# A change to a kernel

A Trainium2 kernel in raw Bass. Each change is traced through the code before it is run; then its result is given, and at the end why.

## The inputs

From the reference program:

~~~python
D_MODEL = 1024
BATCH = 1
SEQ = 256
DEPTH = 2
MIX_WIDTH = D_MODEL
HEAD_DIM = 64
ATTN_WIDTH = D_MODEL // 2
N_Q_HEADS = ATTN_WIDTH // HEAD_DIM
N_KV_HEADS = N_Q_HEADS // 4
KV_WIDTH = N_KV_HEADS * HEAD_DIM
WINDOW = 128
BLOCK = 128
ROPE_THETA = 500000.0
ROPE_DIM = HEAD_DIM // 4
CONV_WIDTH = D_MODEL // 4
CONV_K = 3
POOL_WIDTH = D_MODEL // 4
POOL_WINDOWS = (2, 4, 8, 16)
POOL_GROUP = POOL_WIDTH // len(POOL_WINDOWS)
IN_WIDTH = ATTN_WIDTH + 2 * KV_WIDTH + 3 * CONV_WIDTH + POOL_WIDTH
IN_SPLITS = (ATTN_WIDTH,
             ATTN_WIDTH + KV_WIDTH,
             ATTN_WIDTH + 2 * KV_WIDTH,
             ATTN_WIDTH + 2 * KV_WIDTH + CONV_WIDTH,
             ATTN_WIDTH + 2 * KV_WIDTH + 2 * CONV_WIDTH,
             ATTN_WIDTH + 2 * KV_WIDTH + 3 * CONV_WIDTH)
PEER_HEADS = 8
PEER_NKEYS = 128
PEER_EXPERTS = PEER_NKEYS * PEER_NKEYS
PEER_QDIM = 256
PEER_TOPK = 16
PEER_CHUNK = 128
EPS = 1e-6
MASK_VALUE = -1e30
RMS_EPS = 1e-6
Q_BLOCK = 128
def setup_inputs(seed=0):
    out = dict(first_inputs(seed))
    for name, value in second_inputs(seed + 1).items():
        if name != "x":
            out[name + "_2"] = value
    return out
def setup_inputs(seed=0):
    import zlib
    import numpy as np
    out = dict(_drawn_inputs(seed))
    spreads = {}
    factors = {'norm1_g': 3.192,
     'norm2_g': 20.043,
     'q_norm_g': 8.0,
     'k_norm_g': 8.0,
     'attn_sink': 8.0,
     'mla_q_norm_2': 5.907,
     'mla_kv_norm_2': 2.963,
     'pool_scale': 2.942,
     'rel_bias_2': 3.349,
     'norm_mix_post_2': 6.021,
     'norm_mlp_pre_2': 5.667,
     'norm_mlp_post_2': 6.268,
     'diff_lambda_2': 6.849,
     'diff_subln_2': 8.0}
    for name, (base, spread) in spreads.items():
        noise = np.random.default_rng([zlib.crc32(name.encode()), seed]).standard_normal(out[name].shape)
        drawn = base * np.exp(spread * noise) if base else spread * noise
        out[name] = __import__('jax').numpy.asarray(drawn.astype(out[name].dtype))
    for name, factor in factors.items():
        out[name] = (out[name] * factor).astype(out[name].dtype)
    return out
~~~

## The kernel

This version passes the check below. Parts that the changes do not touch are left out, as marked.

~~~python
from contextlib import ExitStack
import numpy as np
import concourse.bass as bass
from concourse import mybir
F32 = mybir.dt.float32
F32R = mybir.dt.float32r
I32 = mybir.dt.int32
U32 = mybir.dt.uint32
ALU = mybir.AluOpType
ACT = mybir.ActivationFunctionType
X = mybir.AxisListType.X
P = 128
D = 1024
S = 256
T = S // P
KD = D // P
# ... lines 17 to 22 left out
PH, PK = 8, 16
NKEYS = 128
PLACES = 2
HALVES = ((0, 0), (0, 1), (1, 0))
# ... lines 27 to 32 stand in the diff
LQ = NOPE + ROPE2
QR, KVR = 256, 128
# ... lines 35 to 44 left out
ROUND_MAGIC = 1.5 * 2 ** 23
# ... lines 46 to 48 left out
class Ring:
    def __init__(self, full, free, uses, per_full=1):
        self.full, self.free, self.per_full = full, free, per_full
        self.at, self.per, self.base, self.nth = {}, {}, {}, {}
# ... lines 53 to 62 left out
    def buf(self, block, name):
        return self.at[block, name]
# ... lines 65 to 68 left out
    def free_at(self, block, l, name):
        return self.free[self.buf(block, name)], self.count(block, l, name)
    def full_at(self, block, l, name, more=0):
        return self.full[self.buf(block, name)], (self.count(block, l, name) + more) * self.per_full
    def emptied_at(self, block, l, name):
        return self.free[self.buf(block, name)], self.count(block, l, name) + 1
    def full_sem(self, block, name):
        return self.full[self.buf(block, name)]
    def free_sem(self, block, name):
        return self.free[self.buf(block, name)]
class Signal:
    def __init__(self, sem, a=0, b=0, step=1, primed=0):
        self.sem, self.step, self.primed = sem, step, primed
        self.per = {"a": a, "b": b}
        self.base = {"a": 0, "b": DEPTH * a}
    def at(self, block, l, k):
        return self.sem, (self.base[block] + l * self.per[block] + k) * self.step + self.primed
    def two_before(self, block, l, k):
        return self.sem, self.base[block] + l * self.per[block] + k
class Region:
    def __init__(self, tensor, start=0):
        self.t, self.at = tensor, start
    def take(self, *shape):
        n = int(np.prod(shape))
        v = self.t[:, self.at:self.at + n]
        self.at += n
        if len(shape) == 2:
            v = v.rearrange("p (a b) -> p a b", a=shape[0])
        elif len(shape) == 3:
            v = v.rearrange("p (a b c) -> p a b c", a=shape[0], b=shape[1])
        elif len(shape) == 4:
            v = v.rearrange("p (a b c d) -> p a b c d", a=shape[0], b=shape[1], c=shape[2])
        return v
def spread(ap, axis, n):
    v = ap.unsqueeze(axis)
    shape = list(v.shape)
    shape[axis] = n
    return v.broadcast_to(shape)
SLABS_A = [f"in{i}" for i in range(4)] + ["out0", "out1"] + [f"wq{i}" for i in range(4)]
SLABS = {
# ... lines 109 to 137 left out
PACK_AT = {}
# ... lines 139 to 158 left out
def two_blocks(nc, io, out):
    ctx = ExitStack()
    with ctx:
        def sem(name):
            return ctx.enter_context(nc.semaphore(name))
        def sb(name, shape, dt=F32):
            return ctx.enter_context(nc.sbuf_tensor(name, shape, dt))
        acc = ctx.enter_context(nc.psum_tensor("acc", [P, 2, 4, S], F32))
        prob_ps = ctx.enter_context(nc.psum_tensor("prob_ps", [P, 2, 512], F32))
        turn_ps = ctx.enter_context(nc.psum_tensor("turn_ps", [P, 2, 512], F32))
        gate_ps = acc[:].rearrange("p b n s -> p b (n s)")
        y_ps = acc[:].rearrange("p b (n x) s -> p b n (x s)", n=2)
        slabs = Ring([sem("slab_full0"), sem("slab_full1")], [None, None], SLABS, per_full=32)
        accs = Ring([sem("acc_full0"), sem("acc_full1")], [sem("acc_free0"), sem("acc_free1")], ACCS)
        turns = Ring([sem("turn_full0"), sem("turn_full1")], [sem("turn_free0"), sem("turn_free1")], TURNS)
        probs = Ring([sem("prob_full0"), sem("prob_full1")], [sem("prob_free0"), sem("prob_free1")], PROBS)
        consts_in = sem("consts_in")
# ... lines 176 to 179 left out
        piece_in = [sem(f"piece_in{p}") for p in range(4)]
        bias_row_in = sem("bias_row_in")
        ada_used, ada_sum = sem("ada_used"), sem("ada_sum")
        ada_out, ada_kept = sem("ada_out"), sem("ada_kept")
        htr_hi = Signal(sem("htr_hi"), a=1)
# ... lines 185 to 192 left out
        post_gains = Signal(sem("post_gains"), b=3, step=16)
        up_weights = Signal(sem("up_weights"), b=4, step=16)
# ... lines 195 to 198 left out
        pre_gain = Signal(sem("pre_gain"), b=1, step=16)
# ... lines 200 to 206 left out
        sink_exp = Signal(sem("sink_exp"), a=4, b=0)
        conv_ready = Signal(sem("conv_ready"), a=1, b=0)
# ... lines 209 to 216 stand in the diff
        act_rows = Signal(sem("act_rows"), a=S // TOKG)
        gates_full = Signal(sem("gates_full"), a=S // TOKG, primed=2)
# ... lines 219 to 225 left out
        u_in = [Signal(sem(f"u_in{q}"), a=NKEYS // PLACES, step=16) for q in range(PLACES)]
        v_in = [Signal(sem(f"v_in{q}"), a=NKEYS // PLACES, step=16) for q in range(PLACES)]
# ... lines 228 to 242 left out
        t5_out = sem("t5_out")
        t5_skew = sem("t5_skew")
# ... lines 245 to 249 left out
        passed = {e: sem(f"passed_{e}") for e in ("sp", "pe", "dve", "pool")}
        x = sb("x", [P, T, D])
        ident = sb("ident", [P, P])
        iota = sb("iota", [P, P])
        small = sb("small", [P, 1024])
        with ExitStack() as first:
            arena, slab, hT = (first.enter_context(nc.sbuf_tensor(n, shape, F32)) for n, shape in
                               (("arena", [P, ARENA]), ("slab", [P, 2, 4096]), ("hT", [P, KD, S])))
        with ExitStack() as second:
            def half(name, shape, dt=F32R):
                return second.enter_context(nc.sbuf_tensor(name, shape, dt))
            half("beside_gates", [P, NKEYS * S + D + 2 * S], F32)
            hTr = half("hTr", [P, 2, KD, S])
# ... lines 263 to 267 left out
        expert_v = slab[:, 0, 2 * D:4 * D].rearrange("p (q d) -> p q d", q=PLACES)
        sr = Region(small)
# ... lines 270 to 275 stand in the diff
        rden = sr.take(2, 4)
        mx = sr.take(4)
        nm = sr.take(2, 4)
        esink = sr.take(2, 4)
        sinks = sr.take(8)
        dsum = sr.take(16)
# ... lines 282 to 290 left out
        ang, turnsN, redu, absr = sr.take(48), sr.take(48), sr.take(48), sr.take(48)
        turn_keys = sr.take(3, STEP * TOKG)
        second_keys = sr.take(STEP * TOKG)
# ... lines 294 to 299 stand in the diff
        hn = ra.take(T, D)
        z = ra.take(T, D)
# ... lines 302 to 330 left out
        rb = Region(arena, 8192 + 2048)
        scores = rb.take(T, 16, NKEYS)
        pqT = rb.take(2, 4, S)
# ... lines 334 to 346 stand in the diff
        gate2 = rc.take(D)
        ga = rc.take(2, S)
        cbc = rc.take(KD, P)
        keys0, keysT = rc.take(2, P), rc.take(2, P)
        ada_acc = rc.take(2, 512)
        bias_row = rc.take(512)
# ... lines 353 to 365 left out
        bias = rd.take(8, T, S)
# ... lines 367 to 392 left out
        with ExitStack() as third:
            def place(name, *shape, dt=F32R):
                return third.enter_context(nc.sbuf_tensor(name, [P, *shape], dt))
# ... lines 396 to 415 left out
        skewed = r5.take(8, T, S)
# ... lines 417 to 422 left out
        t5_dram = nc.dram_tensor("t5_rows", [8, 512], F32).ap()
# ... lines 424 to 468 left out
            sp.sem_inc(passed["sp"], 1)
# ... lines 470 to 472 left out
        def packed(block, l, name, n=4096, k=None, width=512):
            src = io[f"pack_{block}"][l][:, PACK_AT[block][name]:PACK_AT[block][name] + n]
# ... lines 475 to 478 left out
            src = src.rearrange("p (k n) -> p k n", k=k)
            return [(dst[:, a:a + k // 2], src[:, a:a + k // 2]) for a in (0, k // 2)]
        def ada_piece_in(sp, pieces, row, l, i, p, s):
# ... lines 482 to 484 left out
                    sp.sem_inc(passed["sp"], 1)
# ... lines 486 to 489 left out
            first = i * 4096 + 1024 * p
            cols = slice(first, first + 1024) if isinstance(i, int) else bass.ds(first, 1024)
            sp.dma_start(pieces[:, p], io["pack_a"][l][:, cols].rearrange("p (k n) -> p k n", k=2))\
                .then_inc(piece_in[p], 16)
        def slabs_a(sp, l):
            if l == 0:
                sp.dma_start(cT, io["c_turned"]).then_inc(c_in, 16)
            for i, name in enumerate(SLABS["a"][l]):
# ... lines 498 to 503 left out
                if l == 0:
                    if name == "ada3":
                        sp.dma_start(x[:], io["x"][0].rearrange("(t p) d -> p t d", p=P)).then_inc(x_in, 16)
                        at = PACK_AT["a"]["ada0"]
                        for h in range(2):
# ... lines 509 to 515 stand in the diff
            v = io["peer_v"][l].rearrange("(n p) d -> n p d", p=P)
            sp.wait_ge(*accs.full_at("a", l, "wq2"))
            sp.sem_inc(passed["sp"], 1)
# ... lines 519 to 521 left out
            def next_u(i, q):
                sp.wait_ge(*ut_dve.at("a", l, i - 1))
                sp.sem_inc(passed["sp"], 1)
                sp.dma_start(expert_u[:, q], u[i]).then_inc(u_in[q].sem, 16)
            def next_v(i, q):
                sp.wait_ge(*v_lo.at("a", l, i - 1))
                sp.sem_inc(passed["sp"], 1)
# ... lines 529 to 546 left out
                        sp.sem_inc(passed["sp"], 1)
# ... lines 548 to 562 left out
        def mlp_raw(name, where=slab):
            ks = KD if name.startswith("up") else 4
            v = where[:, slabs.buf("b", name), :]
            return lambda h: v[:, 2048 * h:2048 * h + 2048].rearrange("p (k n) -> p k n", k=ks)
        def mlp_source(name, l):
            src = io["pack_b"][l][:, PACK_AT["b"][name]:PACK_AT["b"][name] + 4096]
# ... lines 569 to 594 left out
                    sp.sem_inc(passed["sp"], 1)
# ... lines 596 to 629 left out
                sp.sem_inc(passed["sp"], 1)
# ... lines 631 to 636 left out
        def _(pe):
# ... lines 638 to 643 left out
            def w8(block, name):
                v = slab_at(name, block).rearrange("p (k n) -> p k n", k=KD)
                return lambda k, a=0, n=512: v[:, k, a:a + n]
# ... lines 647 to 654 left out
            def columns_T(dst, w, lhs, a):
                for k in range(KD):
                    ins = pe.matmul(dst, w(k, a, P), lhs[:, k, :], start=(k == 0), stop=(k == KD - 1))
                return ins
            def gemm_T(block, l, use):
                w = w8(block, use)
                pe.wait_ge(*slabs.full_at(block, l, use))
                pe.wait_ge(*accs.free_at(block, l, use))
                for j in range(4):
                    ins = columns_T(acc[:, accs.buf(block, use), j, :], w, hT, j * P)
                ins.then_inc(accs.full_sem(block, use), 1)
# ... lines 666 to 754 left out
            for l in range(DEPTH):
                def ada_added(s, dst):
                    pe.wait_ge(ada_sum, s + 1)
                    pe.matmul(dst, ones, ada_acc[:, s % 2], start=True, stop=True).then_inc(ada_out, 1)
# ... lines 759 to 852 left out
                pe.wait_ge(*accs.emptied_at("a", l, "pool1"))
                gemm_nat("a", l, "out0", lhs=mixT)
                if l == 0:
                    pe.wait_ge(ada_kept, 4)
                    ada_added(5, prob_ps[:, 0])
                    ada_added(6, prob_ps[:, 1])
# ... lines 859 to 883 stand in the diff
                    pe.wait_ge(t5_skew, 16 * 16)
                    pe.wait_ge(t5_kept, 1)
                    for h in range(8):
                        if h >= 2:
                            pe.wait_ge(t5_done, h - 1)
                        pe.matmul(prob_ps[:, h % 2, :], flip, skewed[:, h].rearrange("p t s -> p (t s)"),
# ... lines 890 to 897 stand in the diff
                pe.wait_ge(*accs.emptied_at("a", l, "s2"))
                pe.wait_ge(*accs.emptied_at("a", l, "s3"))
# ... lines 900 to 911 left out
                pe.wait_ge(*accs.emptied_at("a", l, "s3"))
# ... lines 913 to 923 left out
                def combine(i, m, first=False, last=False):
                    pe.wait_ge(*wt_ready.at("a", l, i + 1))
                    pe.wait_ge(*v_lo.at("a", l, i + 1))
                    for t in range(T):
                        for k, (wh, vh) in enumerate(HALVES):
                            for n in range(2):
                                ins = pe.matmul(y_ps[:, t, n, :], wtr[:, m % 2, wh, t * P:t * P + P],
                                                vr[:, vh, n * 512:n * 512 + 512],
                                                start=first and k == 0, stop=last and k == 2)
                    if last:
                        ins.then_inc(y_full.sem, 1)
# ... lines 935 to 940 stand in the diff
                activations(2, 2)
                combine(1, 1)
                def four(first):
# ... lines 944 to 968 left out
            for l in range(DEPTH):
# ... lines 970 to 1096 left out
                for j in range(8):
                    pe.wait_ge(*u_ready.at("b", l, j + 1))
                    for n in range(GC):
# ... lines 1100 to 1108 left out
                        if j == 7:
                            ins.then_inc(accs.full_sem("b", f"dn{n}"), 1)
# ... lines 1111 to 1115 left out
        def keep_turned(eng, block, l, use, dst, rows=P, n=512):
            eng.wait_ge(*turns.full_at(block, l, use))
            src = turn_ps[0:rows, turns.buf(block, use), 0:n]
            if len(dst.shape) == 3:
                src = src.rearrange("p (k s) -> p k s", k=dst.shape[1])
            copy(eng, dst, src).then_inc(turns.free_sem(block, use), 1)
        def copy(eng, dst, src):
            return eng.copy(dst, src) if eng is nc.scalar else eng.tensor_copy(dst, src)
        def keep_probs(eng, block, l, g, i):
            use = f"pt{g}_{i}"
# ... lines 1126 to 1162 stand in the diff
            def load(sem, dst, src):
                act.dma_start(dst, src).then_inc(sem, 16)
            def wide(row, n):
                return row.unsqueeze(0).broadcast_to([P, n])
            def keep_acc(block, l, use, *pairs):
                act.wait_ge(*accs.full_at(block, l, use))
                for dst, src in pairs[:-1]:
                    act.copy(dst, src)
                act.copy(*pairs[-1]).then_inc(accs.free_sem(block, use), 1)
            def nat(block, use, n=512):
                return acc_nat(accs.buf(block, use), n)
            def whole(block, use):
                return acc[:, accs.buf(block, use)]
# ... lines 1176 to 1193 left out
            act.wait_ge(c_in, 16)
            act.activation(csg, cT, ACT.Exp, scale=-1.0).then_inc(c_exp, 1)
# ... lines 1196 to 1202 stand in the diff
            def small_params(l):
                pr = params.sem
                load(pr, qg, wide(io["q_norm_g"][l], HD))
# ... lines 1206 to 1218 left out
            def ada_copied(s, dst, src):
                act.wait_ge(ada_out, s)
                act.copy(dst, src).then_inc(ada_kept, 1)
            for l in range(DEPTH):
# ... lines 1223 to 1255 left out
                for g in range(4):
                    keep_probs(act, "a", l, g, 0)
                    if g + 2 < 4:
                        act.wait_ge(*turns.full_at("a", l, f"pv{g}"))
# ... lines 1260 to 1264 left out
                if l == 0:
                    for s in (5, 6):
                        ada_copied(s, mod_flat[:, 512 * ADA_ORDER[s]:512 * ADA_ORDER[s] + 512], prob_ps[:, (s - 1) % 2])
                for n in range(GC):
                    x_squares((l, f"x{n}"), [(x[:, t, 512 * n:512 * n + 512], sq[:, n, t:t + 1]) for t in range(T)],
# ... lines 1270 to 1311 stand in the diff
                    act.wait_ge(t5_saved, 16)
# ... lines 1313 to 1320 left out
                def gates_out(n, j):
                    act.wait_ge(*gates_full.at("a", l, n + 1))
                    src = gate_ps[:, j % 2, :].rearrange("p (q e) -> p e q", q=TOKG)
                    at = bass.ds(n * TOKG, TOKG) if not isinstance(n, int) else slice(n * TOKG, n * TOKG + TOKG)
                    act.copy(G[:, :, at], src).then_inc(gates_kept.sem, 1)
# ... lines 1326 to 1343 left out
                def u_high(i, m, place):
# ... lines 1345 to 1347 left out
                    act.copy(utr[:, m % 2, 0], expert_u[:, m % 2]).then_inc(ut_act.sem, 1)
                def gelu(i, m):
# ... lines 1350 to 1352 left out
                    act.activation(ga[:, m % 2, :], prob_ps[:, m % 2, 0:S], ACT.Gelu).then_inc(gelu_done.sem, 1)
                def v_high(i, m, place):
                    act.wait_ge(*v_in[m % 2].at("a", l, place + 1))
                    if not (isinstance(i, int) and i == 0):
                        act.wait_ge(*v_used.at("a", l, i))
                    act.copy(vr[:, 0], expert_v[:, m % 2]).then_inc(v_hi.sem, 1)
                u_high(0, 0, 0)
                act.wait_ge(*htr_lo.at("a", l, 1))
                for i in range(3):
                    u_high(i + 1, i + 1, (i + 1) // 2)
                    gelu(i, i)
# ... lines 1364 to 1369 left out
                if l == DEPTH - 1:
# ... lines 1371 to 1373 left out
                    load(pre_gain.sem, wpre, wide(io["norm_mix_pre_2"][0], D))
# ... lines 1375 to 1406 left out
            for l in range(DEPTH):
# ... lines 1408 to 1548 left out
                for g in range(4):
                    act.wait_ge(*turns.full_at("b", l, f"hm_{g}"))
                    act.copy(hm_r[0][:, 2 * g:2 * g + 2].rearrange("p k s -> p (k s)"),
                             turn_ps[:, turns.buf("b", f"hm_{g}"), :]).then_inc(hm_hi.sem, 1)
                for i in range(16):
                    if i < 15:
                        slab_high(i + 1)
                    if i < 8:
                        use = f"up{i}"
                        act.wait_ge(*accs.full_at("b", l, use))
                        if i >= 2:
                            act.wait_ge(*u_ready.at("b", l, i - 1))
                        act.activation(relu_b[:, i % 2], whole("b", use), ACT.Relu).then_inc(accs.free_sem("b", use), 1)
                for n in range(GC):
                    acc_squares(f"dn{n}", n)
        @block_.gpsimd
        def _(pool):
# ... lines 1566 to 1579 stand in the diff
                with nc.gpsimd.Fori(0, S // TOKG // STEP) as it:
                    nc.gpsimd.tensor_copy(second_keys, pairsT[:, 1, bass.ds(it * (STEP * TOKG), STEP * TOKG)])
                    nc.gpsimd.drain()
                    for j in range(STEP):
                        n = it * STEP + j
                        nc.gpsimd.wait_ge(*gates_full.two_before("a", l, n + 1))
                        nc.gpsimd.sem_inc(passed["pool"], 1)
# ... lines 1587 to 1596 left out
        def _(dve_):
# ... lines 1598 to 1648 left out
            def ada_first(s):
                for p in range(4):
                    if p == 0:
                        if s >= 3:
                            dve.wait_ge(ada_out, s - 2)
                        dve.wait_ge(bias_row_in, 16 * s)
                    ada_piece(s, p, start_pieces, ada_acc[:, s % 2], bias_row)
                dve.drain().then_inc(ada_sum, 1)
# ... lines 1657 to 1695 left out
            def attended(block, l, g):
# ... lines 1697 to 1699 left out
                src = turn_ps[:, turns.buf(block, use), :].rearrange("p (u e) -> p u e", u=4)[:, :, 0:dvw]
# ... lines 1701 to 1703 left out
                elif g < 4:
# ... lines 1705 to 1707 left out
                    dve.tensor_tensor(o4, src, spread(r, 2, dvw), ALU.mult).then_inc(turns.free_sem(block, use), 1)
# ... lines 1709 to 1715 left out
                src = src.rearrange("p (hh t) e -> p hh t e", hh=2)
                r = r.rearrange("p (hh t) -> p hh t", hh=2)
                for hh in range(2):
                    ins = dve.tensor_tensor(dst[:, hh], src[:, hh], spread(r[:, hh], 2, dvw), ALU.mult)
# ... lines 1720 to 1725 stand in the diff
            dve.drain()
            dve.reciprocal(csg, csg)
# ... lines 1728 to 1730 left out
            dve.tensor_copy(cbc, spread(cac, 2, P)).then_inc(c_ready, 1)
            def angles():
                dve.wait_ge(consts_in, 16 * N_CONSTS)
# ... lines 1734 to 1757 left out
            for l in range(DEPTH):
# ... lines 1759 to 1842 left out
                for n in range(GC):
                    use, cols = f"out{n}", slice(512 * n, 512 * n + 512)
                    if l == 0 and n == 0:
                        dve.wait_ge(ada_kept, 6)
                        dve.scalar_tensor_tensor(gain2, mod[:, 4], 1.0, gain2, ALU.add, ALU.mult)
                    dve.wait_ge(*accs.full_at("a", l, use))
                    dve.tensor_tensor(hn[:, :, cols], acc_nat(accs.buf("a", use)), spread(mod[:, 2, cols], 1, T), ALU.mult)\
                        .then_inc(accs.free_sem("a", use), 1)
# ... lines 1851 to 1856 left out
                modulated("a", l, 3, mod[:, 3])
                for g in (1, 3):
# ... lines 1859 to 1865 stand in the diff
                    dve.drain()
                    for s, v, i in rows:
                        dve.max_index(i[:, 0:8], v[:, 0:8], s)
                    dve.drain()
                    for s, v, i in rows:
                        dve.match_replace(s, v[:, 0:8], s, -3.4e38)
                    dve.drain()
                    for s, v, i in rows:
# ... lines 1874 to 1919 stand in the diff
                dve.drain()
                with dve.Fori(0, S // TOKG // STEP) as it:
                    dve.tensor_copy(turn_keys, pairsT[:, :, bass.ds(it * (STEP * TOKG), STEP * TOKG)])
# ... lines 1923 to 2168 left out
def constants():
# ... lines 2170 to 2181 left out
    large = 16 + (np.log(nf / np.float32(16)) / np.float32(np.log(64.0)) * np.float32(16)).astype(np.int32)
    bucket = np.where(n < 16, n, np.minimum(large, BUCKETS - 1))
# ... lines 2184 to 2189 stand in the diff
        "k_flip": np.ascontiguousarray(np.eye(P, dtype=np.float32)[::-1]),
        "k_iota": np.broadcast_to(np.arange(P, dtype=np.float32), (P, P)).copy(),
        "k_window": tiles(np.where(np.abs(rel) <= 128, 0.0, NEG)),
        "k_causal": tiles(np.where(rel >= 0, 0.0, NEG)),
# ... lines 2194 to 2200 stand in the diff
    return u.reshape(DEPTH, NKEYS, NKEYS, KD, P).transpose(0, 1, 4, 3, 2).reshape(DEPTH, NKEYS, P, D)
def pack_a(w):
    out = []
    for l in range(DEPTH):
        parts = []
        for name in PACKED["a"]:
            stem, i = name.rstrip("0123456789"), int(name[len(name.rstrip("0123456789")):])
            src = w[{"ada": "w_ada", "in": "w_in", "out": "w_out", "wq": "peer_wq"}[stem]][l]
            parts.append(folded(src[:, 512 * i:512 * i + 512]))
        out.append(np.concatenate(parts, axis=1))
# ... lines 2211 to 2233 left out
        out.append(np.concatenate(parts, axis=1))
# ... lines 2235 to 2237 left out
def kernel(**inputs):
# ... lines 2239 to 2241 left out
    arrays, io = {}, {}
# ... lines 2243 to 2248 left out
    for name, a in {**inputs, **constants()}.items():
        a = np.ascontiguousarray(a)
        arrays[f"in_{name}"] = a
        io[name] = nc.dram_tensor(f"in_{name}", a.shape, mybir.dt.from_np(a.dtype), kind="ExternalInput").ap()
# ... lines 2253 to 2256 left out
~~~

## The check

Each version is built for the chip and then run in the instruction-level simulator with its race detector on. The run must end, and the outputs must be finite and agree with the reference within bounds. A version can fail by a data race, a semaphore race, a deadlock, NaN or inf, wrong values, a read of memory that it has not written, or a refusal by the build. The simulator fills memory that was never written with NaN and refuses most reads of bytes that still belong to an earlier tile. The race detector takes semaphore waits and drains, with what follows from them, as order. Queue order serves between TensorE's matmuls and transposes, except in the row-tile case below; on another engine it does not order a compute instruction's write after an earlier compute instruction's read, whatever the distance. It also counts as data races, when nothing orders them, two engines on one PSUM bank and 32-partition quadrant, reads included; two matmuls from different row tiles of one tiling mode into one bank and quadrant; and two Pool instructions in which different Q7 cores both read or both write the same 16 partitions, the cores being counted from each operand's start partition. A wait on an engine's compute instruction covers its earlier compute instructions. Most reads of SBUF or PSUM bytes last written under another tensor's name are refused, padding included.

## Change 1, to the kernel above

~~~diff
--- before.py
+++ after.py
@@ -27,6 +27,9 @@
 TOKG = 8
 STEP = 4
 POOLQ = 4
+POOLH = 5
+CANDS = 64
+ROWS = ((0, 0, 16), (1, 16, 8), (2, 24, 8), (3, 32, 8), (4, 40, 4), (5, 44, 4), (6, 48, 4), (7, 52, 4))
 ACTQ = 2
 DH, MH, LH = 4, 4, 8
 NOPE, ROPE2, VD = 64, 32, 64
@@ -209,8 +212,12 @@
         mix_ready = Signal(sem("mix_ready"), a=1, b=4)
         top_ready = Signal(sem("top_ready"), a=1)
         top_exp = Signal(sem("top_exp"), a=1)
-        places_ready = Signal(sem("places_ready"), a=3)
-        picked = Signal(sem("picked"), a=3)
+        wq_half, pq_half = Signal(sem("wq_half"), a=4), Signal(sem("pq_half"), a=4)
+        s_half, sk_half = Signal(sem("s_half"), a=4), Signal(sem("sk_half"), a=4)
+        lists_ready = Signal(sem("lists_ready"), a=PH)
+        cand_ready = Signal(sem("cand_ready"), a=PH)
+        places_ready = Signal(sem("places_ready"), a=POOLH)
+        picked = Signal(sem("picked"), a=POOLH)
         pairs_ready = Signal(sem("pairs_ready"), a=2)
         gated_rows = Signal(sem("gated_rows"), a=S // TOKG)
         plain_rows = Signal(sem("plain_rows"), a=S // TOKG)
@@ -270,6 +277,7 @@
         var = sr.take(32)
         rstd = sr.take(32)
         neghalf, freqs = sr.take(32), sr.take(24)
+        row_at, row_part, col_part = sr.take(PK), sr.take(PK), sr.take(PK)
         cosA, sinA = sr.take(T, 8), sr.take(T, 8)
         cosB, sinB = sr.take(T, 16), sr.take(T, 16)
         den = sr.take(2, 4)
@@ -294,6 +302,7 @@
         act_keys = sr.take(STEP * TOKG)
         ones = sr.take(P)
         sq = sr.take(2, T)
+        lead, pool_lead = sr.take(T, PK + 1), sr.take(T, PK + 1)
         assert sr.at <= 1024
         G = Region(arena).take(NKEYS, S)
         ra = Region(arena)
@@ -334,13 +343,11 @@
         top_v = rb.take(T, 2 * PH, PK)
         top_i = rb.take(T, 2 * PH, PK)
         top_f = rb.take(T, 2 * PH, PK)
-        cand = rb.take(T, PH, PK * PK)
+        cand = rb.take(T, PH, CANDS)
         best = rb.take(T, PH, PK)
         best_p = rb.take(T, PH * PK)
-        best_h = rb.take(2, T, PH * PK)
-        best_hf = rb.take(2, T, PH * PK)
-        pick = rb.take(2 * T, 2 * PK * PK)
-        pool_pick = rb.take(2 * T, 2 * PK * PK)
+        pick, pool_pick = rb.take(T, PK * PK), rb.take(T, PK * PK)
+        pick_t, pool_t = rb.take(4 * T, PK), rb.take(4 * T, PK)
         pairs = rb.take(3, T, PH * PK)
         assert rb.at <= NKEYS * S, rb.at
         rc = Region(arena, NKEYS * S)
@@ -509,7 +516,14 @@
                             sp.dma_start(start_w[:, 4 * h:4 * h + 4],
                                          io["pack_a"][0][:, at + 2048 * h:at + 2048 * h + 2048]
                                          .rearrange("p (k n) -> p k n", k=4)).then_inc(start_slab, 16)
-                    for s in {"ada3": (0,), "in1": (1, 2), "in3": (3, 4), "out1": (5, 6, 7), "wq1": (8,)}.get(name, ()):
+                    if name == "wq3":
+                        sp.wait_ge(t5_out, 16)
+                        for h in range(8):
+                            for t in range(T):
+                                sp.dma_start(skewed[:, h, t, :],
+                                             bass.AP(t5_dram.tensor, h * 512 + (P if t == 0 else 0), [[1, P], [1, S]]))\
+                                    .then_inc(t5_skew, 16)
+                    for s in {"ada3": (0,), "in1": (1, 2), "in3": (3, 4), "out1": (5, 6, 7), "wq3": (8,)}.get(name, ()):
                         for p in range(4):
                             ada_piece_in(sp, start_pieces, bias_row, 0, ADA_ORDER[s], p, s)
             u = io["peer_u"][l]
@@ -859,25 +873,42 @@
                 gemm_nat("a", l, "out1", lhs=mixT)
                 turn_halves("a", l, "h2_", 3)
                 wait_turned("a", l, "h2_2", "h2_3", "keys")
-                def route(c):
-                    pe.wait_ge(*accs.emptied_at("a", l, f"wq{c}"))
-                    pe.wait_ge(*accs.free_at("a", l, f"s{c}"))
-                    b = accs.buf("a", f"s{c}")
+                def queries(h):
+                    c, odd = divmod(h, 2)
+                    use = f"wq{c}"
+                    if not odd:
+                        pe.wait_ge(*slabs.full_at("a", l, use))
+                    if not odd and c:
+                        pe.wait_ge(*pq_half.at("a", l, c))
+                    elif c or not odd:
+                        pe.wait_ge(*accs.free_at("a", l, use))
+                    for j in (2 * odd, 2 * odd + 1):
+                        ins = columns_T(acc[:, accs.buf("a", use), j, :], w8("a", use), hT, j * P)
+                    ins.then_inc(accs.full_sem("a", use) if odd else wq_half.sem, 1)
+                def route(h):
+                    c, odd = divmod(h, 2)
+                    use = f"s{c}"
+                    pe.wait_ge(*(accs.emptied_at("a", l, f"wq{c}") if odd else pq_half.at("a", l, c + 1)))
+                    if not odd and c:
+                        pe.wait_ge(*sk_half.at("a", l, c))
+                    elif c or not odd:
+                        pe.wait_ge(*accs.free_at("a", l, use))
                     for t in range(T):
-                        for j in range(4):
-                            ins = pe.matmul(acc[:, b, 2 * t + j // 2, (j % 2) * P:(j % 2) * P + P],
-                                            pqT[:, c % 2, j, t * P:t * P + P], keysT[:, j % 2, :],
+                        for f in range(2):
+                            ins = pe.matmul(acc[:, accs.buf("a", use), 2 * odd + t, f * P:f * P + P],
+                                            pqT[:, c % 2, 2 * odd + f, t * P:t * P + P], keysT[:, f, :],
                                             start=True, stop=True)
-                    ins.then_inc(accs.full_sem("a", f"s{c}"), 1)
-                for c in range(4):
-                    gemm_T("a", l, f"wq{c}")
-                    route(c)
-                    if l == 0 and c == 0:
+                    ins.then_inc(accs.full_sem("a", use) if odd else s_half.sem, 1)
+                queries(0)
+                for h in range(PH):
+                    if h + 1 < PH:
+                        queries(h + 1)
+                    route(h)
+                    if l == 0 and h == 1:
                         pe.wait_ge(ada_kept, 6)
                         ada_added(7, prob_ps[:, 0])
-                        ada_added(8, prob_ps[:, 1])
                         pe.wait_ge(t5_in, 64)
-                        pe.wait_ge(ada_kept, 8)
+                        pe.wait_ge(ada_kept, 7)
                         pe.matmul(prob_ps[0:8, 0, :], relb[0:BUCKETS, :], onehot[0:BUCKETS, :], start=True, stop=True)\
                             .then_inc(t5_row, 1)
                 if l == 0:
@@ -890,8 +921,18 @@
                                   start=True, stop=False)
                         pe.matmul(prob_ps[:, h % 2, :], ident[:], causal_a, start=False, stop=True).then_inc(t5_flip, 1)
                     pe.wait_ge(t5_done, 8)
+                    pe.wait_ge(bias_row_in, 16 * 8)
+                    pe.matmul(prob_ps[:, 0], ones, bias_row, start=True, stop=False)
+                    for p in range(4):
+                        pe.wait_ge(piece_in[p], 8 * 16 + 16)
+                        for k in range(2):
+                            ins = pe.matmul(prob_ps[:, 0], cbc[:, 2 * p + k, :], start_pieces[:, p, k],
+                                            start=False, stop=(p == 3 and k == 1))
+                        ins.then_inc(ada_used, 1)
+                    pe.drain().then_inc(ada_out, 1)
+                    pe.sem_inc(ada_sum, 1)
                 pe.wait_ge(*pairs_ready.at("a", l, 1))
-                pe.wait_ge(*picked.at("a", l, 3))
+                pe.wait_ge(*picked.at("a", l, POOLH))
                 turn("a", l, "pairs0", [pairs[:, i, t, :] for i in range(2) for t in range(T)])
                 pe.wait_ge(*pairs_ready.at("a", l, 2))
                 turn("a", l, "pairs1", [pairs[:, 2, t, :] for t in range(T)])
@@ -935,6 +976,8 @@
                     else:
                         ins.then_inc(v_used.sem, 1)
                 pe.wait_ge(*htr_lo.at("a", l, 1))
+                if l == 0:
+                    pe.wait_ge(ada_kept, 8)
                 activations(0, 0)
                 activations(1, 1)
                 combine(0, 0, first=True)
@@ -1126,37 +1169,42 @@
             eng.wait_ge(*probs.full_at(block, l, use))
             dst = pT_of(block)[:, g % 2, 2 * i:2 * i + 2].rearrange("p u k s -> p (u k s)")
             copy(eng, dst, prob_ps[:, probs.buf(block, use), :]).then_inc(probs.free_sem(block, use), 1)
-        def pick_keys(eng, scratch, c):
-            tf = top_f.rearrange("p t (h f) k -> p t h f k", f=2)
-            io16 = iota[:, 0:PK]
-            ks = slice(2 * c * PK, (2 * c + 2) * PK)
-            p5 = scratch.rearrange("p (f t) (a m) -> p f t a m", f=2, m=PK)
+        def chosen(eng, scratch, at, marks, op, table, dst):
             on_pool = eng is nc.gpsimd
-            for f in range(2):
-                for t in range(T):
-                    eng.tensor_tensor(p5[:, f, t], spread(best_hf[:, f, t, ks], 2, PK), spread(io16, 1, 2 * PK),
-                                      ALU.subtract if on_pool else ALU.is_equal)
+            p4 = scratch.rearrange("p t (k m) -> p t k m", m=PK)
+            eng.tensor_tensor(p4, spread(at, 3, PK), spread(spread(marks, 1, PK), 1, T), ALU.subtract if on_pool else op)
             eng.drain()
             if on_pool:
-                eng.tensor_scalar(scratch, scratch, 0.0, None, ALU.is_equal)
+                eng.tensor_scalar(scratch, scratch, 0.0, None, op)
                 eng.drain()
-            for f in range(2):
-                for t in range(T):
-                    p4 = p5[:, f, t].rearrange("p (h k) m -> p h k m", h=2)
-                    eng.tensor_tensor(p4, p4, spread(tf[:, t, 2 * c:2 * c + 2, f], 2, PK), ALU.mult)
+            eng.tensor_tensor(p4, p4, spread(table, 2, PK), ALU.mult)
             eng.drain()
             if on_pool:
                 for w in (8, 4, 2):
-                    for f in range(2):
-                        for t in range(T):
-                            eng.tensor_tensor(p5[:, f, t, :, 0:w], p5[:, f, t, :, 0:w], p5[:, f, t, :, w:2 * w], ALU.add)
+                    eng.tensor_tensor(p4[:, :, :, 0:w], p4[:, :, :, 0:w], p4[:, :, :, w:2 * w], ALU.add)
                     eng.drain()
-                for f in range(2):
-                    ins = eng.tensor_tensor(pairs[:, f, :, ks], p5[:, f, :, :, 0], p5[:, f, :, :, 1], ALU.add)
-                return ins
-            for f in range(2):
-                ins = eng.tensor_reduce(pairs[:, f, :, ks], p5[:, f], X, ALU.add)
-            return ins
+                return eng.tensor_tensor(dst, p4[:, :, :, 0], p4[:, :, :, 1], ALU.add)
+            return eng.tensor_reduce(dst, p4, X, ALU.add)
+        def pick_keys(eng, scratch, tables, led, h):
+            ks = slice(h * PK, h * PK + PK)
+            at, part, step, where = (tables[:, i * T:i * T + T] for i in range(4))
+            eng.tensor_copy(at, best_p.bitcast(U32)[:, :, ks])
+            eng.tensor_tensor(led[:, :, 1:PK + 1], top_f[:, :, 2 * h], spread(row_part, 1, T), ALU.add)
+            eng.drain()
+            eng.tensor_tensor(step, led[:, :, 1:PK + 1], led[:, :, 0:PK], ALU.subtract)
+            eng.tensor_scalar(part, at, -1.0 / CANDS, None, ALU.mult)
+            eng.drain()
+            chosen(eng, scratch, at, row_at, ALU.is_ge, step, where)
+            eng.drain()
+            eng.tensor_tensor(part, part, where, ALU.add)
+            eng.drain()
+            eng.tensor_scalar(where, part, ROUND_MAGIC, None, ALU.add)
+            eng.drain()
+            eng.tensor_scalar(pairs[:, 0, :, ks], where, ROUND_MAGIC, None, ALU.subtract)
+            eng.drain()
+            eng.tensor_tensor(part, pairs[:, 0, :, ks], part, ALU.subtract)
+            eng.drain()
+            return chosen(eng, scratch, part, col_part, ALU.is_equal, top_f[:, :, 2 * h + 1], pairs[:, 1, :, ks])
         @block_.scalar
         def _(act):
             act = nc.scalar
@@ -1196,7 +1244,7 @@
             act.wait_ge(tiles_clear, 1)
             load(start_bias, bias0[0:1], io["b_ada"][0:1, 0:2048])
             load(gains_in.sem, gain1, wide(io["norm1_g"][0], D))
-            load(consts_in, small[:, 64:120], io["k_small"])
+            load(consts_in, small[:, 64:168], io["k_small"])
             load(consts_in, ident[:], io["k_ident"])
             load(consts_in, posi.bitcast(I32), io["pos_turned"])
             load(consts_in, iota[:], io["k_iota"])
@@ -1270,42 +1318,62 @@
                               sm.rearrange("p a b s -> p (a b s)"))
                 for g in (0, 2):
                     keep_turned(act, "a", l, f"h2_{g}", hT[:, 2 * g:2 * g + 2, :])
-                def wq_kept(c):
-                    keep_acc("a", l, f"wq{c}", (pqT[:, c % 2], whole("a", f"wq{c}")))
-                def s_kept(c):
-                    src = whole("a", f"s{c}").rearrange("p (t x) s -> p t (x s)", t=2)
-                    keep_acc("a", l, f"s{c}", (scores[:, :, 4 * c:4 * c + 4].rearrange("p t b k -> p t (b k)"), src))
+                def wq_kept(h):
+                    c, odd = divmod(h, 2)
+                    use = f"wq{c}"
+                    act.wait_ge(*(accs.full_at("a", l, use) if odd else wq_half.at("a", l, c + 1)))
+                    act.copy(pqT[:, c % 2, 2 * odd:2 * odd + 2], whole("a", use)[:, 2 * odd:2 * odd + 2])\
+                        .then_inc(accs.free_sem("a", use) if odd else pq_half.sem, 1)
+                def s_kept(h):
+                    c, odd = divmod(h, 2)
+                    use = f"s{c}"
+                    act.wait_ge(*(accs.full_at("a", l, use) if odd else s_half.at("a", l, c + 1)))
+                    act.copy(scores[:, :, 2 * h:2 * h + 2].rearrange("p t b k -> p t (b k)"),
+                             whole("a", use)[:, 2 * odd:2 * odd + 2])\
+                        .then_inc(accs.free_sem("a", use) if odd else sk_half.sem, 1)
+                def candidates(h):
+                    act.wait_ge(*lists_ready.at("a", l, h + 1))
+                    act.copy(top_f[:, :, 2 * h:2 * h + 2], top_i.bitcast(U32)[:, :, 2 * h:2 * h + 2])
+                    for t in range(T):
+                        first, second = top_v[:, t, 2 * h], top_v[:, t, 2 * h + 1]
+                        for i, at, n in ROWS:
+                            act.activation(cand[:, t, h, at:at + n], second[:, 0:n], ACT.Identity, bias=first[:, i:i + 1])
+                        ins = act.activation(cand[:, t, h, 56:64], first[:, 8:16], ACT.Identity, bias=second[:, 0:1])
+                    ins.then_inc(cand_ready.sem, 1)
                 if l == 0:
                     load(t5_in, onehot[0:BUCKETS, :], io["k_onehot"])
                     load(t5_in, relb[0:BUCKETS, :], io["rel_bias_2"])
                     load(t5_in, flip, io["k_flip"])
                     load(t5_in, causal_a, io["k_causal"].rearrange("p t s -> p (t s)"))
-                for c in range(4):
-                    wq_kept(c)
-                    s_kept(c)
-                    if l == 0 and c == 0:
-                        for s in (7, 8):
-                            ada_copied(s, gate2[:, 512 * (s - 7):512 * (s - 7) + 512], prob_ps[:, (s - 1) % 2])
+                wq_kept(0)
+                for h in range(PH):
+                    if h + 1 < PH:
+                        wq_kept(h + 1)
+                    s_kept(h)
+                    if l == 0 and h == 1:
+                        ada_copied(7, gate2[:, 0:512], prob_ps[:, 0])
                         act.wait_ge(t5_row, 1)
                         act.copy(t5row[0:8, :], prob_ps[0:8, 0, :]).then_inc(t5_kept, 1)
                         act.wait_ge(t5_kept, 1)
                         load(t5_out, t5_dram, t5row[0:8, :])
-                    if l == 0 and c == 1:
-                        act.wait_ge(t5_out, 16)
-                        for h in range(8):
-                            for t in range(T):
-                                load(t5_skew, skewed[:, h, t, :],
-                                     bass.AP(t5_dram.tensor, h * 512 + (P if t == 0 else 0), [[1, P], [1, S]]))
+                    if h:
+                        candidates(h - 1)
                 if l == 0:
                     for h in range(8):
+                        if h == 3:
+                            candidates(PH - 1)
                         act.wait_ge(t5_flip, h + 1)
                         act.copy(skewed[:, h].rearrange("p t s -> p (t s)"), prob_ps[:, h % 2, :]).then_inc(t5_done, 1)
                     act.wait_ge(t5_done, 8)
                     load(t5_saved, bias_dram, skewed.rearrange("p h t s -> p (h t s)"))
-                act.copy(hTr[:, 0], hT[:]).then_inc(htr_hi.sem, 1)
+                else:
+                    candidates(PH - 1)
                 act.wait_ge(*top_ready.at("a", l, 1))
                 b2 = pairs[:, 2].rearrange("p t k -> p (t k)")
                 act.activation(b2, b2, ACT.Exp).then_inc(top_exp.sem, 1)
+                if l == 0:
+                    ada_copied(8, gate2[:, 512:1024], prob_ps[:, 0])
+                act.copy(hTr[:, 0], hT[:]).then_inc(htr_hi.sem, 1)
                 keep_turned(act, "a", l, "pairs0", pairsT[:, 0:2])
                 act.wait_ge(*turns.emptied_at("a", l, "pairs1"))
                 if l == 0:
@@ -1566,14 +1634,15 @@
             def inverse_roots(block, l, k, n):
                 nc.gpsimd.wait_ge(*var_ready.at(block, l, k))
                 nc.gpsimd.tensor_tensor(rstd[:, 0:n], var[:, 0:n], neghalf[:, 0:n], ALU.pow).then_inc(rstd_ready.sem, 1)
+            nc.gpsimd.memset(pool_lead, 0.0)
             nc.gpsimd.wait_ge(consts_in, 16 * N_CONSTS)
             for l in range(DEPTH):
                 for k, n in enumerate((T, T * QKH, T)):
                     inverse_roots("a", l, k + 1, n)
-                for c in range(3):
-                    nc.gpsimd.wait_ge(*places_ready.at("a", l, c + 1))
+                for h in range(POOLH):
+                    nc.gpsimd.wait_ge(*places_ready.at("a", l, h + 1))
                     nc.gpsimd.sem_inc(passed["pool"], 1)
-                    pick_keys(nc.gpsimd, pool_pick, c).then_inc(picked.sem, 1)
+                    pick_keys(nc.gpsimd, pool_pick, pool_t, pool_lead, h).then_inc(picked.sem, 1)
                     nc.gpsimd.drain()
                 nc.gpsimd.wait_ge(*turns.emptied_at("a", l, "pairs0"))
                 nc.gpsimd.sem_inc(passed["pool"], 1)
@@ -1720,6 +1789,7 @@
                 ins.then_inc(turns.free_sem(block, use), 1)
             dve.memset(bias0, 0.0)
             dve.memset(bias_row, 0.0)
+            dve.memset(lead, 0.0)
             dve.memset(ones, 1.0).then_inc(tiles_clear, 1)
             dve.wait_ge(c_exp, 1)
             dve.tensor_scalar(csg, csg, 1.0, None, ALU.add)
@@ -1859,7 +1929,6 @@
                     keep_turned(dve, "a", l, f"h2_{g}", hT[:, 2 * g:2 * g + 2, :])
                 if l == 0:
                     ada_first(7)
-                    ada_first(8)
                 def best16(rows):
                     for s, v, i in rows:
                         dve.max(v[:, 0:8], s)
@@ -1874,46 +1943,43 @@
                         dve.max(v[:, 8:16], s)
                     dve.drain()
                     for s, v, i in rows:
-                        dve.max_index(i[:, 8:16], v[:, 8:16], s)
-                    dve.drain()
+                        ins = dve.max_index(i[:, 8:16], v[:, 8:16], s)
+                    return ins
                 bu, tu = best_p.bitcast(U32), top_i.bitcast(U32)
-                bh = best_h.bitcast(U32)
-                tv = top_v.rearrange("p t (h f) k -> p t h f k", f=2)
-                for c in range(4):
-                    lists, hs, ks = range(4 * c, 4 * c + 4), range(2 * c, 2 * c + 2), slice(2 * c * PK, (2 * c + 2) * PK)
-                    dve.wait_ge(*accs.emptied_at("a", l, f"s{c}"))
+                def lists(h):
+                    c, odd = divmod(h, 2)
+                    dve.wait_ge(*(accs.emptied_at("a", l, f"s{c}") if odd else sk_half.at("a", l, c + 1)))
                     dve.sem_inc(passed["dve"], 1)
-                    best16([(scores[:, t, b], top_v[:, t, b], tu[:, t, b]) for t in range(T) for b in lists])
-                    for t in range(T):
-                        dve.tensor_copy(top_f[:, t, 4 * c:4 * c + 4], tu[:, t, 4 * c:4 * c + 4])
-                        for h in hs:
-                            dve.tensor_tensor(cand[:, t, h].rearrange("p (i j) -> p i j", i=PK),
-                                              spread(tv[:, t, h, 0], 2, PK), spread(tv[:, t, h, 1], 1, PK), ALU.add)
-                    dve.drain()
-                    best16([(cand[:, t, h], best[:, t, h], bu[:, t, h * PK:(h + 1) * PK]) for t in range(T) for h in hs])
-                    dve.tensor_scalar(bh[:, 0, :, ks], bu[:, :, ks], 4, None, ALU.logical_shift_right)
-                    dve.tensor_scalar(bh[:, 1, :, ks], bu[:, :, ks], 15, None, ALU.bitwise_and)
-                    dve.drain()
-                    for f in range(2):
-                        ins = dve.tensor_copy(best_hf[:, f, :, ks], bh[:, f, :, ks])
-                    if c < 3:
+                    best16([(scores[:, t, b], top_v[:, t, b], tu[:, t, b]) for t in range(T) for b in (2 * h, 2 * h + 1)])\
+                        .then_inc(lists_ready.sem, 1)
+                def best_of(h):
+                    dve.wait_ge(*cand_ready.at("a", l, h + 1))
+                    dve.sem_inc(passed["dve"], 1)
+                    ins = best16([(cand[:, t, h], best[:, t, h], bu[:, t, h * PK:(h + 1) * PK]) for t in range(T)])
+                    if h < POOLH:
                         ins.then_inc(places_ready.sem, 1)
-                        continue
-                    dve.drain()
-                    ins = pick_keys(dve, pick, c)
-                ins.then_inc(pairs_ready.sem, 1)
+                lists(0)
+                for h in range(1, PH):
+                    lists(h)
+                    best_of(h - 1)
+                    if h > POOLH:
+                        dve.drain()
+                        pick_keys(dve, pick, pick_t, lead, h - 1)
+                best_of(PH - 1)
+                dve.drain()
                 bflat = best.rearrange("p t h k -> p (t h) k")
                 gflat = pairs[:, 2].rearrange("p t (h k) -> p (t h) k", k=PK)
                 dve.tensor_tensor(gflat, bflat, bflat[:, :, 0:1].broadcast_to([P, T * PH, PK]), ALU.subtract)\
                     .then_inc(top_ready.sem, 1)
+                pick_keys(dve, pick, pick_t, lead, PH - 1).then_inc(pairs_ready.sem, 1)
+                dve.wait_ge(*top_exp.at("a", l, 1))
+                dve.tensor_reduce(dsum, gflat, X, ALU.add)
+                dve.drain()
+                dve.reciprocal(dsum, dsum)
+                dve.drain()
+                dve.tensor_tensor(gflat, gflat, spread(dsum, 2, PK), ALU.mult).then_inc(pairs_ready.sem, 1)
                 dve.wait_ge(*htr_hi.at("a", l, 1))
                 dve.tensor_tensor(hTr[:, 1], hT[:], hTr[:, 0].bitcast(F32), ALU.subtract).then_inc(htr_lo.sem, 1)
-                dve.wait_ge(*top_exp.at("a", l, 1))
-                dve.tensor_reduce(dsum, gflat, X, ALU.add)
-                dve.drain()
-                dve.reciprocal(dsum, dsum)
-                dve.drain()
-                dve.tensor_tensor(gflat, gflat, spread(dsum, 2, PK), ALU.mult).then_inc(pairs_ready.sem, 1)
                 keep_turned(dve, "a", l, "pairs1", pairsT[:, 2], n=S)
                 dve.wait_ge(*turns.emptied_at("a", l, "pairs0"))
                 dve.sem_inc(passed["dve"], 1)
@@ -2184,6 +2250,7 @@
     onehot = np.zeros((BUCKETS, 512), np.float32)
     for r in range(511):
         onehot[bucket[max(255 - r, 0)], r] = 1.0
+    row_at = np.array([at for _, at, _ in ROWS] + list(range(56, 64)), np.float32)
     lam = [0.8 - 0.6 * np.exp(-0.3 * l) for l in range(DEPTH)]
     return {
         "k_ident": np.eye(P, dtype=np.float32),
@@ -2194,7 +2261,8 @@
         "k_pool": np.ascontiguousarray(pool.reshape(T, P, 4 * S).transpose(1, 0, 2)).reshape(P, T * 4 * S),
         "k_onehot": onehot,
         "k_small": np.tile(np.concatenate([np.full(32, -0.5), 500000.0 ** (-np.arange(0, 16, 2) / 16),
-                                           10000.0 ** (-np.arange(16) * 2.0 / 32)]).astype(np.float32), (P, 1)),
+                                           10000.0 ** (-np.arange(16) * 2.0 / 32), row_at, row_at / CANDS,
+                                           np.arange(PK) / CANDS]).astype(np.float32), (P, 1)),
         "k_lam": np.array([[v, 1.0 - v] for v in lam], np.float32),
     }
 def turned_blocks(u):
~~~

### Trace

1. Hunks in order.
 - Constants: `POOLH`, `CANDS = 64`, `ROWS`.
 - Signals: `wq_half`, `pq_half`, `s_half`, `sk_half`, `lists_ready` and `cand_ready` are new; `places_ready` and `picked` go to 5.
 - `small`: `row_at`, `row_part`, `col_part`, `lead`, `pool_lead`.
 - `rb`: `cand` and the pick scratch shrink; `best_h` and `best_hf` go.
 - SP: the skew loads come here under "wq3", and ada set 8 moves from "wq1" to "wq3".
 - PE: queries and route per head; ada set 8 becomes matmuls into `prob_ps[:, 0]`; a wait on `ada_kept` 8 before `activations`.
 - `pick_keys` is rewritten around `chosen`.
 - ACT: `k_small` widened; half copies; `candidates`; `htr_hi` later.
 - Pool: 5 heads. DVE: per-head lists. Constants: `row_at`.

2. Is the candidate set complete? A pair (i, j) of two sorted lists can be in the best 16 only if (i+1)(j+1) ≤ 16. Row 0 needs 16, row 1 needs 8, row 2 needs 5 (has 8), row 3 needs 4 (has 8), row 4 needs 3 and rows 5 to 7 need 2 (all have 4). Rows 8 to 15 need column 0 and sit at 56 to 63. The total is 16+8+8+8+16+8 = 64, every slot written.

3. Decoding. `led[m+1] = key[m] + row_at[m]/64` and `led[0] = 0`. The steps telescope, so the `is_ge` sum gives key + row_at/64. Adding `-at/64` gives key − col/64, exact in fp32. Since col ≤ 15, the offset is below 0.24, and the magic add rounds to key. `pairs[:, 0] - part` is then col/64, which equals one `col_part`. Position 60: row_at 60, col 0, row 12. Values hold.

4. Constants: `small[:, 64:168]` is 104 columns; 32+8+16+16+16+16 = 104. `neghalf` 32 and `freqs` 24 end at 120 and three takes of 16 end at 168. `small` has takes in unseen lines, so its total cannot be formed; the printed ones leave about 148 words under 1024. `rb` shrinks.

5. Accumulator halves. `acc` is [P,2,4,256] fp32, so j 0,1 are one 2 KiB bank and j 2,3 the next. `queries(0)` waits `free_at wq0`, and `queries(1)` uses the other bank already free by that wait. `queries(2)` waits `pq_half` 1, the copy of j 0,1, while ACT may still read j 2,3 in another bank. `queries(3)` waits `free_at wq1`, met by `wq_kept(1)`. Routes follow the same form: `route(2)` on `sk_half` 1, `route(3)` on `free_at s1`. Layer 1 starts at base 4. No bank is shared.

6. `pqT` reuse: `wq_kept(4)` overwrites `pqT[:, 0, 0:2]` after `wq_half` 3, raised by `queries(4)`, which PE issues after `route(2)`. Reads by `route(0)` and `route(1)` are earlier PE instructions, so the wait covers them. `wq_kept(5)` likewise follows `route(3)`.

7. Does the loop of PE, ACT and DVE stall? PE: q0, q1, r0, q2, r1, t5 row, q3, r2. ACT: k0, k1, s0, k2, s1, ada 7, t5, candidates(0), k3, s2. `lists(1)` needs s1; `best_of(0)` needs candidates(0), which needs `lists(0)`. Last trip: `lists(7)` needs s7, `best_of(6)` needs candidates(6), both issued in ACT's h = 7. Candidates(7) comes in the t5 loop at h = 3 (l = 0) or after the loop, needing only `lists(7)`. No cycle.

8. SP at "wq3": it waits `t5_out` 16 after the wq3 slab branch. The t5 row needs only q2, r1, ada 7 (pieces sent at "out1") and `t5_in`. PE's flips need `t5_skew` 256 = 16 loads × 16, all from SP. Nothing there waits on set 8 in a circle.

9. Ada 8 counts. `bias_row_in` 128 follows the DVE form `16 * s`; `piece_in[p]` 144 is the ninth load. `ada_out` is 7 after `ada_added(7)`, and the drain makes 8, the value `ada_copied(8)` waits for. `ada_sum` gets its ninth increment on PE after PE itself waited for 8; later DVE increments follow PE's pairs turns. `ada_used` gets four, one per piece. The first lines of `ada_piece_in` are left out, so its exact counts are not read.

10. Ada 8 arithmetic and memory. `bias_row` was cleared and only a row loaded, so `ones` sums it into all partitions; `cbc` holds `cac` across 128 columns; k = 2p + j covers 0 to 7. One group has one start. Bank 0 was last read by ACT's flip copy, closed by `t5_done` 8. Its next writer, `activations(0, 0)`, waits `ada_kept` 8, and this also orders `gate2` for the later consumers through PE.

11. Does `hTr` overwrite `cbc`? `beside_gates` is NKEYS·S + D + 2S, exactly gate2 plus ga, so `hTr` begins on `cbc`, with keysT, `ada_acc` and `bias_row` under it. The copy into `hTr[:, 0]` now stands after `ada_copied(8)`, which waits for PE's drain; DVE writes `hTr[:, 1]` after `htr_hi`. That move closes a real overlap. Placements of `start_pieces` and `skewed` are left out; whether they overlap is not shown.

12. DVE and Pool hazards. `pick_keys` drains between each write and its reader, and between the last `scratch` read and its next write. `best16` lost its final drain; its reader on DVE is preceded by `dve.drain()`, and Pool's by `places_ready`. `top_f` is written by ACT before `cand_ready`; DVE waits that, and Pool inherits it. `bflat` is read after a drain. The Exp in place follows `top_ready`, and the sum follows `top_exp`.

13. Legality. `chosen` operands have three free dims; Pool subtracts, then compares with `tensor_scalar`. No Pool operand is in PSUM and all start at partition 0. The uint32 reads by ACT and Pool convert to fp32; the Trainium skill's ScalarE and DVE pages give fp32 internal compute, and it does not say more on Pool's copy. ACT's bias is a [P,1] fp32 operand, one fused add.

14. First writes: `lead` and `pool_lead` are cleared on the engine that reads column 0, and sit in `small`, outside G, so layer 1 still finds zero. Tables and scratch are written before reading in each head.

15. Weighing: the riskiest access is PE's late read of `cbc`, `bias_row` and `start_pieces`, closed for `hTr` by `act.copy(hTr[:, 0], hT[:])` standing after `ada_copied(8, ...)`. Residual risk lies in the unseen placement of `start_pieces` against `skewed` and the total of `small`. No fault follows from the printed lines; a pass is forecast.

Verdict before the run: it passes the check (chance of passing: 76 in 100).

### Result

The version passed the check. It also gave the right result on a Trainium2 chip.

## Why change 1 passed

A near version read memory that it had not written, or went out of bounds:

~~~text
RuntimeError: Attempt to read data for sbuf tensor arena (id: 10) accessed memory that's potentially conflicting with
  - hTr (line 267, 
~~~

From that version to this one:

~~~diff
--- before.py
+++ after.py
@@ -1369,8 +1369,10 @@
                 else:
                     candidates(PH - 1)
-                act.copy(hTr[:, 0], hT[:]).then_inc(htr_hi.sem, 1)
                 act.wait_ge(*top_ready.at("a", l, 1))
                 b2 = pairs[:, 2].rearrange("p t k -> p (t k)")
                 act.activation(b2, b2, ACT.Exp).then_inc(top_exp.sem, 1)
+                if l == 0:
+                    ada_copied(8, gate2[:, 512:1024], prob_ps[:, 0])
+                act.copy(hTr[:, 0], hT[:]).then_inc(htr_hi.sem, 1)
                 keep_turned(act, "a", l, "pairs0", pairsT[:, 0:2])
                 act.wait_ge(*turns.emptied_at("a", l, "pairs1"))
@@ -1423,6 +1425,4 @@
                         act.wait_ge(*v_used.at("a", l, i))
                     act.copy(vr[:, 0], expert_v[:, m % 2]).then_inc(v_hi.sem, 1)
-                if l == 0:
-                    ada_copied(8, gate2[:, 512:1024], prob_ps[:, 0])
                 u_high(0, 0, 0)
                 act.wait_ge(*htr_lo.at("a", l, 1))
@@ -1973,12 +1973,12 @@
                     .then_inc(top_ready.sem, 1)
                 pick_keys(dve, pick, pick_t, lead, PH - 1).then_inc(pairs_ready.sem, 1)
+                dve.wait_ge(*top_exp.at("a", l, 1))
+                dve.tensor_reduce(dsum, gflat, X, ALU.add)
+                dve.drain()
+                dve.reciprocal(dsum, dsum)
+                dve.drain()
+                dve.tensor_tensor(gflat, gflat, spread(dsum, 2, PK), ALU.mult).then_inc(pairs_ready.sem, 1)
                 dve.wait_ge(*htr_hi.at("a", l, 1))
                 dve.tensor_tensor(hTr[:, 1], hT[:], hTr[:, 0].bitcast(F32), ALU.subtract).then_inc(htr_lo.sem, 1)
-                dve.wait_ge(*top_exp.at("a", l, 1))
-                dve.tensor_reduce(dsum, gflat, X, ALU.add)
-                dve.drain()
-                dve.reciprocal(dsum, dsum)
-                dve.drain()
-                dve.tensor_tensor(gflat, gflat, spread(dsum, 2, PK), ALU.mult).then_inc(pairs_ready.sem, 1)
                 keep_turned(dve, "a", l, "pairs1", pairsT[:, 2], n=S)
                 dve.wait_ge(*turns.emptied_at("a", l, "pairs0"))
~~~

`beside_gates` takes NKEYS·S + D + 2·S words, exactly G plus `gate2` and `ga`, so `hTr` begins where `cbc` begins. Its 4096 words cover `cbc`, `keysT`, `ada_acc` and `bias_row`. Change 1 makes PE read `cbc` and `bias_row` late, in the ada set 8 matmuls after `t5_done` 8.

The code orders this: PE's `pe.drain().then_inc(ada_out, 1)` follows the last matmul, `ada_copied(8, ...)` waits `ada_out` 8, and ACT issues `act.copy(hTr[:, 0], hT[:])` only after it. DVE writes `hTr[:, 1]` after `htr_hi`, so it follows too. In layer 1 the set 8 block is absent.

In the near version that copy stood before the `top_ready` wait, and `ada_copied(8, ...)` stood just before `u_high(0, 0, 0)`. ACT had waited for PE's flips but not for its set 8 matmuls, so nothing held `hTr` back while PE waited for set 8's pieces. The message names a read of `arena` against `hTr`. It does not name the instruction; likely it is a matmul reading `cbc`, which the first half of `hTr` overwrites. The deciding rule, from the check's stated terms and the message, is that most reads of SBUF or PSUM bytes last written under another tensor's name are refused.

The chip run was of the passing version; the near version on a chip is not run.

The trace in hindsight. The forecast was right. Step 11 decided it: it placed `hTr` on `cbc` from the `beside_gates` size and named the moved copy as the line that closes the overlap. Step 9 gives the counts under it: `ada_out` 7 after `ada_added(7)`, 8 after the drain.

Recounted: 64 candidates, 104 words for `k_small`, 876 printed words in `small` leaving 148, and 144 for `piece_in`.

The pass settles the open total of `small`, since the build accepted it, and that the unseen placement of `start_pieces` against `skewed` raised no fault in the simulator. Steps 4, 9 and 11 named left-out lines without resting a verdict on them. Step 13's Pool uint32 copy was open; the values came out right.

To carry over. When a change moves a read of a scratch buffer later, find which other tensor is placed over those bytes and check that its first write waits for the moved read's completion.
